# A change to a kernel

A Trainium2 kernel in raw Bass. Each change is traced through the code before it is run; then its result is given, and at the end why.

## The inputs

From the reference program:

~~~python
D_MODEL = 1024
BATCH = 1
SEQ = 512
DEPTH = 2
N_MIXERS = 2
N_MLA = (DEPTH + 1) // 2
N_HGRN = DEPTH // 2
MLA_HEADS = 8
MLA_Q_LORA = 512
MLA_KV_LORA = 256
MLA_NOPE = 128
MLA_ROPE = 64
MLA_V = 128
ROPE_BASE = 10000.0
ATTN_BLOCK = 128
HGRN_HEADS = 8
HGRN_DK = D_MODEL // HGRN_HEADS
HGRN_DV = D_MODEL // HGRN_HEADS
HGRN_CHUNK = 32
D_FF = 4 * D_MODEL
EPS = 1e-6
CHUNK = 64
Q_BLOCK = 128
A_HEADS = 8
A_LAT = 128
IDX_HEADS = 8
IDX_DIM = 64
TOPK_MAX = 256
A_Q_COLS = A_HEADS * A_LAT
A_IN_COLS = A_Q_COLS + A_LAT + IDX_HEADS * IDX_DIM + IDX_DIM + IDX_HEADS
B_HEADS = D_MODEL // 256
B_DK = D_MODEL // B_HEADS
B_DV = 2 * B_DK
B_IN_COLS = 2 * D_MODEL + 2 * (B_HEADS * B_DV)
D_FF_2 = 2816
CONV_W = 3
N_A = (DEPTH + N_MIXERS - 1) // N_MIXERS
N_B = DEPTH // N_MIXERS
_drawn_inputs = setup_inputs
def setup_inputs(seed=0):
    out = dict(first_inputs(seed))
    for name, value in second_inputs(seed + 1).items():
        if name != "x":
            out[name + "_2"] = value
    return out
def setup_inputs(seed=0):
    import zlib
    import numpy as np
    out = dict(_drawn_inputs(seed))
    spreads = {}
    factors = {'hgrn_lb_logits': 7.977,
     'norm_mix_g_2': 3.666,
     'norm_ffn_g_2': 5.184,
     'a_q_g_2': 8.0,
     'a_k_g_2': 8.0,
     'a_iq_g_2': 8.0,
     'a_ik_g_2': 8.0,
     'b_out_g_2': 8.0,
     'f_conv_b_2': 8.0}
    for name, (base, spread) in spreads.items():
        noise = np.random.default_rng([zlib.crc32(name.encode()), seed]).standard_normal(out[name].shape)
        drawn = base * np.exp(spread * noise) if base else spread * noise
        out[name] = __import__('jax').numpy.asarray(drawn.astype(out[name].dtype))
    for name, factor in factors.items():
        out[name] = (out[name] * factor).astype(out[name].dtype)
    return out
~~~

## The kernel

This version passes the check below. Parts that the changes do not touch are left out, as marked.

~~~python
from contextlib import ExitStack
import numpy as np
import concourse.bass as bass
from concourse import mybir
F32 = mybir.dt.float32
F32R = mybir.dt.float32r
I32 = mybir.dt.int32
ALU = mybir.AluOpType
ACT = mybir.ActivationFunctionType
P = 128
T = 512
TB = T // P
D = 1024
DC = D // P
# ... lines 15 to 25 left out
DSA_HEADS, DSA_LAT, IDX_HEADS, IDX_DIM = 8, 128, 8, 64
# ... lines 27 to 67 left out
    def __init__(self, sem, per=1, credit=0):
        self.sem, self.per, self.credit = sem, per, credit
    def at(self, j, i=0):
        return self.sem, i * self.per + (j + 1 + self.credit)
class Slab:
    def __init__(self, kc, units, parts):
        self.kc, self.units, self.parts = kc, units, parts
        self.loads = len(parts(0))
# ... lines 76 to 80 left out
        self.base = before.end if before else 0
# ... lines 82 to 86 left out
        self.first, at = [], 0
# ... lines 88 to 111 left out
        last = min(self.before_last, self.slabs[-1].units) if self.turns > 1 else self.before_last
# ... lines 113 to 126 left out
def program(nc, x, positions, norm_gains, mla_w_in, mla_q_norm, mla_kv_norm, mla_w_uq, mla_w_ukv, mla_w_o, hgrn_w_in,
# ... lines 128 to 130 left out
    with ExitStack() as ctx:
        def sb(name, width, dt=F32, parts=P):
# ... lines 133 to 135 left out
        def signal(name, per=1, credit=0):
            return Signal(sem(name), per, credit)
# ... lines 138 to 144 left out
        def tile(t, c, width=T):
            return t[:, bass.ds(c * width, width)]
# ... lines 147 to 150 left out
        a_hi, a_lo = sb("a_hi", DC * T, F32R), sb("a_lo", DC * T, F32R)
        g_hi, g_lo = sb("g_hi", DC * T, F32R), sb("g_lo", DC * T, F32R)
        acc = sb("acc", DC * T)
        F = sb("F", 20 * T)
# ... lines 155 to 158 left out
        ident, ones, ones_half = tab["ident"], tab["ones"], tab["ones_half"]
        inv_freq, rope_sign, eps = (tab["small"][:, k:k + 1] for k in range(3))
        zero, halves = tab["small"][:, 3:4], tab["small"][:, 4:6]
# ... lines 162 to 165 left out
        wi_tok = sb("wi_tok", TB * IDX_HEADS)
        iq_log, iq_rstd = sb("iq_log", TB * IDX_HEADS), sb("iq_rstd", TB * IDX_HEADS)
        r_log, r_square, r_col = (sb(n, TB) for n in ("r_log", "r_square", "r_col"))
# ... lines 169 to 174 left out
        tmp = [tile(F, 4), tile(F, 5)]
        psum = [ctx.enter_context(nc.psum_tensor(f"proj{b}", [P, T], F32)) for b in range(RING)]
        aux = [ctx.enter_context(nc.psum_tensor(f"aux{b}", [P, T], F32)) for b in range(4)]
        def rows(ap, width=P):
# ... lines 179 to 181 left out
        at = 0
# ... lines 183 to 223 left out
        def plain(w, k0=0, kc=DC, width=256, col=lambda i: 0):
            v = kpn(w)
            k = k0 if callable(k0) else (lambda i: k0)
            return Slab(kc, width // P, lambda i: [(0, width, v[:, bass.ds(k(i), kc), bass.ds(col(i), width)])])
        stages = []
        def stage(n, slabs):
            s = Stage(stages[-1] if stages else None, n, slabs)
            stages.append(s)
            return s
# ... lines 233 to 257 left out
        def mlp_stage(l):
            return stage(FF // D, [plain(mlp_w1[l], col=lambda i, c=c: i * D + c * 256) for c in range(4)]
                         + [plain(mlp_w2[l], k0=lambda i: i * DC, col=lambda i, c=c: c * 256) for c in range(4)])
        st_mlp = [mlp_stage(0)]
        hg_w = kpn(hgrn_w_in[0])
        st_hg = stage(HG_HEADS, [Slab(DC, 2, lambda i, a=a: [(128 * r, 128, hg_w[:, :, bass.ds(i * P + (a + r) * D, P)])
                                                            for r in range(2)]) for a in (0, 2)])
        st_hg_o = square_out(hgrn_w_o[0])
        st_mlp.append(mlp_stage(1))
        dsa_w = kpn(a_w_in_2[0])
        o1 = DSA_HEADS * DSA_LAT
# ... lines 269 to 277 stand in the diff
            up = kpn(f_w_up_2[l])
            def blocks(n, first, size):
                pairs = [Slab(DC, 2, lambda i, j=j: [(0, P, up[:, :, bass.ds(i * D + (first + j) * P, P)]),
                                                     (P, P, up[:, :, bass.ds(i * D + FF2 + (first + j) * P, P)])])
                         for j in range(size)]
                return stage(n, pairs + [plain(f_w_down_2[l], k0=lambda i: i * DC + first, kc=size,
                                               col=lambda i, c=c: c * 256) for c in range(4)])
# ... lines 285 to 288 left out
        def ret_slabs(part, h):
# ... lines 290 to 292 left out
            if part == "out":
                return [plain(b_w_out_2[0], k0=lambda i: h(i) * (RET_DV // P), kc=RET_DV // P, width=512,
                              col=lambda i, c=c: 512 * c) for c in range(2)]
            c0 = v0 if part == "v" else v0 + dv
            return [plain(w, col=lambda i, c=c: h(i) * RET_DV + c0 + 256 * c) for c in range(2)]
        this, following, final = (lambda i: i), (lambda i: i + 1), (lambda i: RET_HEADS - 1)
# ... lines 299 to 316 left out
        sq_ready, sq_used = signal("sq_ready"), signal("sq_used")
        log_ready, rstd_ready = signal("log_ready"), signal("rstd_ready")
# ... lines 319 to 321 left out
        def log_and_exp(act):
            act.preload_act_table_set("natural_log_exp_and_others")
        class Norm:
            squares = groups_done = 0
            def __init__(self, chunks, turns=1, groups=1, matrix=ones, size=None, bank=aux[0]):
                self.chunks, self.per, self.gper = chunks, chunks * groups, groups
                self.matrix, self.bank, self.size = matrix, bank, size or chunks * P
                self.base, self.gbase = Norm.squares, Norm.groups_done
                Norm.squares += turns * self.per
                Norm.groups_done += turns * groups
            def square(self, act, src, c, g=0, i=0):
                m, n = self.base + g * self.chunks + c, len(sq)
                before = m - n + 1 if c >= n else m - c
                if before > 0:
                    act.wait_ge(sq_used.sem, i * self.per + before)
                act.activation(sq[c % n], src, ACT.Square).then_inc(sq_ready.sem, 1)
            def sum(self, pe, c, g=0, i=0):
                m = self.base + g * self.chunks + c
                if c == 0 and self.gbase + g > 0:
                    pe.wait_ge(log_ready.sem, i * self.gper + self.gbase + g)
                pe.wait_ge(sq_ready.sem, i * self.per + m + 1)
                pe.matmul(self.bank[:], self.matrix[:], sq[c % len(sq)], start=c == 0,
                          stop=c == self.chunks - 1).then_inc(sq_used.sem, 1)
            def sum_tokens(self, pe, c, column, groups):
                m, n = self.base + c, groups.shape[1]
                if c == 0:
                    pe.wait_ge(log_ready.sem, self.gbase)
                pe.wait_ge(sq_ready.sem, m + 1)
                for b in range(TB):
                    k = column(b)
                    last = pe.matmul(self.bank[:, k:k + n], sq[c % 2][:, b * P:b * P + P], groups, start=True, stop=True)
                last.then_inc(sq_used.sem, 1)
            def root(self, act, g=0, i=0, users=None, to=rstd):
                n = self.gbase + g
                if n > 0:
                    act.wait_ge(rstd_ready.sem, i * self.gper + n)
                act.wait_ge(sq_used.sem, i * self.per + self.base + (g + 1) * self.chunks)
                act.activation(log_ms, self.bank[:], ACT.Ln, bias=eps, scale=1.0 / self.size).then_inc(log_ready.sem, 1)
                act.wait_ge(log_ready.sem, i * self.gper + n + 1)
                if users is not None:
                    act.wait_ge(*users)
                act.activation(to, log_ms, ACT.Exp, scale=-0.5).then_inc(rstd_ready.sem, 1)
            def ready(self, g=0, i=0):
                return rstd_ready.sem, i * self.gper + self.gbase + g + 1
        class AddedNorm(Norm):
# ... lines 367 to 369 left out
            def square(self, act, src, c):
                n = len(self.tiles)
                if c == 0 and self.tiles is sq and self.load:
                    log_and_exp(act)
                if self.base > 0 and c == 0:
                    act.wait_ge(sq_used.sem, self.base)
                if c > n:
                    act.wait_ge(sq_used.sem, self.base + c - n)
                act.activation(self.tiles[c % n] if c else self.running, src, ACT.Square).then_inc(sq_ready.sem, 1)
                if c == self.chunks - 1 and self.tiles is not sq and self.load:
                    log_and_exp(act)
            def add(self, dve, c):
# ... lines 382 to 386 left out
            def sum(self, pe):
                if self.gbase > 0:
                    pe.wait_ge(log_ready.sem, self.gbase)
                pe.wait_ge(sq_used.sem, self.base + self.chunks - 1)
                pe.matmul(self.bank[:], ones[:], self.total, start=True, stop=True).then_inc(sq_used.sem, 1)
        class LastDirect(AddedNorm):
            def add(self, dve, c):
# ... lines 394 to 398 left out
            def sum(self, pe):
                if self.gbase > 0:
                    pe.wait_ge(log_ready.sem, self.gbase)
                pe.wait_ge(sq_used.sem, self.base + self.chunks - 2)
                pe.matmul(self.bank[:], ones[:], self.total, start=True, stop=False).then_inc(sq_used.sem, 1)
                pe.wait_ge(sq_ready.sem, self.base + self.chunks)
                pe.matmul(self.bank[:], ones[:], self.tiles[(self.chunks - 1) % len(self.tiles)], start=False,
                          stop=True).then_inc(sq_used.sem, 1)
        class PairedNorm(Norm):
# ... lines 408 to 410 left out
            def square(self, act, src, c, i):
                if c == 0:
                    act.wait_ge(sq_used.sem, i * self.per + self.base)
                if c == 3:
                    act.wait_ge(sq_used.sem, i * self.per + self.base + 1)
                act.activation(sq[c % 2] if c else self.running, src, ACT.Square).then_inc(sq_ready.sem, 1)
            def add(self, dve, c, i):
# ... lines 418 to 422 left out
            def sum(self, pe, i):
                pe.wait_ge(log_ready.sem, i * self.gper + self.gbase)
                pe.wait_ge(sq_used.sem, i * self.per + self.base + 2)
                pe.matmul(self.bank[:], ones[:], self.total, start=True, stop=False).then_inc(sq_used.sem, 1)
                pe.wait_ge(sq_ready.sem, i * self.per + self.base + 4)
                pe.matmul(self.bank[:], ones[:], sq[1], start=False, stop=True).then_inc(sq_used.sem, 1)
# ... lines 429 to 442 left out
        def open_unit(pe, st, j, i):
            pe.wait_ge(lo_split, st.done(j, i))
            if st.base + j >= RING:
                pe.wait_ge(bank_free[st.bank(j)], st.uses(j, i))
        def unit_chunk(pe, st, j, k, kc, hi, lo, k0=0):
            r = st.bank(j)
            w = slice(k * P, k * P + P)
            xh, xl = tile(hi, k0 + k), tile(lo, k0 + k)
            pe.matmul(psum[r][:], w_hi[r][:, w], xh, start=k == 0, stop=False)
            pe.matmul(psum[r][:], w_hi[r][:, w], xl, start=False, stop=False)
            last = pe.matmul(psum[r][:], w_lo[r][:, w], xh, start=False, stop=k == kc - 1)
            if k == kc - 1:
                last.then_inc(unit_done, 1)
        def unit(pe, st, j, kc, hi, lo, i=0, k0=0, ready=None):
            open_unit(pe, st, j, i)
            for k in range(kc):
                if ready:
                    pe.wait_ge(*ready(k))
                unit_chunk(pe, st, j, k, kc, hi, lo, k0)
# ... lines 462 to 487 left out
        def arrived(eng, st, j, i=0):
            eng.wait_ge(unit_done, st.done(j, i))
            return psum[st.bank(j)]
        def taken(st, j):
            return bank_free[st.bank(j)], 1
        def emptied(eng, st, j, i=0):
            eng.wait_ge(bank_free[st.bank(j)], st.uses(j, i) + 1)
# ... lines 495 to 519 left out
            def sum_in_unit(self, pe, st, j, hi, lo):
                open_unit(pe, st, j, 0)
                for k in range(DC):
                    if k == DC // 2:
                        self.norm.sum(pe)
                    unit_chunk(pe, st, j, k, DC, hi, lo)
# ... lines 526 to 536 left out
                        dve.scalar_tensor_tensor(tmp[c % 2], tile(acc, c), gain("norm", self.gain_at + c), rstd,
                                                 ALU.mult, ALU.mult).then_inc(self.scaled.sem, 1)
# ... lines 539 to 542 left out
        class Attention:
# ... lines 544 to 605 left out
            def act(self, act, i, out_hi):
                for s in range(self.n + 5):
# ... lines 608 to 612 left out
                    if s < self.n:
                        w, r = self.keys(s), slice(s % RING, s % RING + 1)
                        act.wait_ge(*self.biased.at(s, i))
                        act.activation(self.pr[s % RING][:, 0:w], self.pr[s % RING][:, 0:w], ACT.Exp,
                                       bias=(row_bias if self.row_scale else row_min)[:, r],
                                       scale=self.row_scale(s)[1] if self.row_scale else -1.0,
# ... lines 619 to 623 left out
        def causal(table, b):
            return tab[table][:, (TB - 1 - b) * P:T]
# ... lines 626 to 629 left out
        pre_mla = LateNorm("norm", 0, tile(F, 12), sq + [tmp[0]] + [tile(F, 8 + k) for k in range(4)], load=True)
# ... lines 631 to 649 left out
        class Mlp:
            def __init__(self, l):
                self.l, self.st = l, st_mlp[l]
                self.pre = LateNorm("norm", 32 * l + 16, tile(F, 8), [tile(F, 10 + k) for k in range(DC - 1)])
# ... lines 654 to 658 left out
            def pe(self, pe):
                def block(i, first):
# ... lines 661 to 666 left out
                    for m in range(DC):
                        unit(pe, self.st, DC + m, DC, g_hi, g_lo, i,
                             ready=(lambda k: self.split.low.at(k, i)) if m == 0 else None)
# ... lines 670 to 718 left out
        class OutProj:
# ... lines 720 to 728 left out
            def pe(self, pe, ready, begun=0):
                if begun:
                    pe.wait_ge(*ready(DC - 1))
# ... lines 732 to 736 left out
            def act(self, act):
                for m in range(DC):
                    bank = arrived(act, self.st, m)
                    self.post.norm.square(act, bank[:], m)
                    act.copy(tile(acc, m), bank[:]).then_inc(*taken(self.st, m))
# ... lines 742 to 749 left out
        pre_hg = LateNorm("norm", 32, tile(F, 7), [tile(F, 10 + k) for k in range(DC - 1)])
# ... lines 751 to 767 left out
        hg_u, hg_state_ready = signal("hg_u"), signal("hg_state_ready", HG_N - 1)
        hg_o, hg_y = signal("hg_o"), signal("hg_y", credit=1)
        n_hg = Norm(1, turns=HG_HEADS, bank=aux[1])
# ... lines 771 to 773 left out
        mlp.append(Mlp(1))
        pre_dsa = LateNorm("mix", 0, tile(F, 14), [tile(F, 6 + k) for k in range(DC - 1)])
        dsa_factor = tile(F, 15)
# ... lines 777 to 795 stand in the diff
        n_dq = Norm(DSA_TURN, groups=DSA_HEADS // DSA_TURN, size=DSA_LAT, bank=aux[2])
        q_ln_ready, q_rough_ready = (signal(f"q_{n}_ready", DSA_HEADS // DSA_TURN) for n in ("ln", "rough"))
        q_step = signal("q_step", 5)
        at_dsa = [Attention(DSA_TURN, 1, DSA_SCALE, [tile(F, k) for k in (10, 11, 18, 19)], sq,
                            lambda t, g=g: (q_rstds[:, g * DSA_COLS + t:g * DSA_COLS + t + 1],
                                            q_rstd_neg[:, g * DSA_COLS + t:g * DSA_COLS + t + 1]))
# ... lines 802 to 808 stand in the diff
                self.pre = LateNorm("ffn", DC * l, tile(F, 14), load=l == 1)
                self.u = [[tile(F, 6 + 2 * s + r) for r in range(2)] for s in range(2)]
                self.x = [[aux[2 * s + r][:] for r in range(2)] for s in range(2)]
                self.parts = []
                for k, (st, first, size) in enumerate(st_ffn[l]):
                    self.parts.append((st, first, size, Split(size, st.turns), shared("ffn_tap2", 2 * size, st.turns),
                                       shared("ffn_tap1", 2 * size, st.turns), shared("ffn_tap0", 2 * size, st.turns),
                                       shared("ffn_silu", size, st.turns)))
                self.last = st_ffn[l][-1]
            def h_at(self, c):
                st, _, size = self.last
# ... lines 820 to 834 left out
            def act(self, act, h_at):
                self.pre.act(act, h_at)
                l = self.l
                for st, first, size, split, tap2, tap1, tap0, silu in self.parts:
                    def block(i):
                        for j in range(size):
                            for s in range(2):
# ... lines 842 to 844 left out
                                act.activation(u, self.x[s][j % 2], ACT.Identity, bias=conv_col(l, 3, c),
                                               scale=conv_col(l, 2, c)).then_inc(tap2.sem, 1)
# ... lines 847 to 850 left out
                            act.copy(tile(g_hi, j), self.x[1][j % 2]).then_inc(split.high.sem, 1)
                    turns(act, st.turns, block)
            def dve(self, dve, then=None):
                dve.wait_ge(*self.pre.norm.ready())
# ... lines 855 to 910 left out
        def _(sp):
# ... lines 912 to 933 left out
            for b in range(TB):
                sp.wait_ge(*out_ready.at(2 * b + 1))
                sp.dma_start(out.rearrange("a t d -> (a t) d")[b * P:b * P + P, :], acc[:, b * D:b * D + D]).then_inc(stored, 16)
            sp.wait_ge(stored, 16 * TB)
# ... lines 938 to 943 stand in the diff
                        pool.wait_ge(loaded[st.slot(q)], st.loaded(q, i))
                        v = raw_view(st.slot(q), s)
                        for m in range(s.units):
                            j = st.first[q] + m
                            r = st.bank(j)
                            if st.base + j >= RING:
# ... lines 950 to 954 left out
                            nothing = zero.rearrange("p (a b) -> p a b", a=1)
# ... lines 956 to 958 left out
                                               ALU.subtract).then_inc(hi_split, 1)
                            pool.wait_ge(hi_split, st.done(j, i))
                            if n:
# ... lines 962 to 967 stand in the diff
            act.dma_start(pos_i.bitcast(I32), positions.partition_broadcast(P)).then_inc(first_in, 16)
            for k in FIRST_TABLES:
# ... lines 970 to 985 left out
            act.activation(lb[:, DC:3 * DC], lb[:, DC:3 * DC], ACT.Exp).then_inc(lb_exp.sem, 1)
# ... lines 987 to 996 left out
            def mla_heads(st, i):
                for a in range(2):
                    for j, dst in ((0, qn[2 * a]), (1, qn[2 * a + 1]), (3, kn[2 * a]), (4, vT[0]), (5, kn[2 * a + 1]), (6, vT[1])):
                        j += PAIR * a
                        bank = arrived(act, st, j)
                        act.copy(dst, bank[:]).then_inc(*taken(st, j))
                        if j in V_AFTER:
                            hh = V_AFTER[j]
                            act.wait_ge(*v_turned.at(hh, i))
                            act.copy(vtok[hh], aux[2 + hh % 2][:]).then_inc(v_ready.sem, 1)
# ... lines 1007 to 1015 left out
            def hg_gates(i):
# ... lines 1017 to 1019 left out
                act.activation(hg_logf, hg_f, ACT.Ln).then_inc(hg_logf_ready.sem, 1)
                log_and_exp(act)
                act.wait_ge(*hg_d_ready.at(0, i))
                act.activation(hg_e[0], hg_d, ACT.Exp).then_inc(hg_e_ready.sem, 1)
                act.activation(hg_e[1], hg_d, ACT.Exp, scale=-1.0).then_inc(hg_e_ready.sem, 1)
                act.activation(hg_e[2], hg_b, ACT.Exp).then_inc(hg_e_ready.sem, 1)
                act.wait_ge(*hg_d2_ready.at(0, i))
                act.activation(hg_e[3], hg_d2, ACT.Exp).then_inc(hg_e_ready.sem, 1)
            def hg_turned(i):
                act.wait_ge(*hg_v_turned.at(0, i))
                act.copy(hg_v, aux[2][:]).then_inc(hg_v_ready.sem, 1)
                act.wait_ge(*hg_k_turned.at(0, i))
                act.copy(hg_kT, aux[1][:]).then_inc(hg_kT_ready.sem, 1)
# ... lines 1033 to 1044 left out
            log_and_exp(act)
            hg_turned(HG_HEADS - 1)
            hg_normed(HG_HEADS - 1)
# ... lines 1048 to 1074 stand in the diff
                act.wait_ge(sq_used.sem, n_dq.base + (g + 1) * DSA_TURN)
                act.wait_ge(*r_factors.at(0))
                for b in range(TB):
                    last = act.activation(act_block(q_ms[:], g, b), act_block(aux[2], g, b), ACT.Identity, bias=eps,
                                          scale=r_square[:, b:b + 1])
                last.then_inc(log_ready.sem, 1)
                act.wait_ge(log_ready.sem, n_dq.gbase + g + 1)
# ... lines 1082 to 1109 stand in the diff
            ffn[0].act(act, lambda c: (bank_free[st_dsa_o.bank(c)], st_dsa_o.uses(c) + 1))
            pre_ret.act(act, ffn[0].h_at)
            def ret_head(st, i, h, last):
                for m in range(RV):
                    act.wait_ge(*ret_v_turned.at(m, h))
                    act.copy(ret_vtok.rearrange("p (b e) -> p b e", b=TB)[:, :, m * P:(m + 1) * P],
# ... lines 1116 to 1121 left out
                for m in range(RV):
                    act.wait_ge(*ret_o.at(m, h))
                    n_ret.square(act, aux[2 + m % 2][:], m, h)
                    act.copy(ret_raw[m], aux[2 + m % 2][:]).then_inc(ret_raw_ready.sem, 1)
# ... lines 1126 to 1136 left out
        def _(dve):
# ... lines 1138 to 1208 left out
            def rotate(st, j, dst, done):
                bank = arrived(dve, st, j)
                dve.tensor_tensor(tmp[0], bank[:], rope_cos, ALU.mult)
                for r in range(0, P, MLA_ROPE // 2):
                    here = slice(r, r + MLA_ROPE // 2)
                    other = r ^ (MLA_ROPE // 2)
                    last = dve.tensor_tensor(tmp[1][here, :], bank[other:other + MLA_ROPE // 2, :], rope_sin[here, :], ALU.mult)
# ... lines 1216 to 1232 left out
                at_mla.dve(dve, i, lambda t: causal("causal", t % TB), lambda hh: tile(a_lo, i * MLA_TURN + hh),
                           lambda hh: tile(a_hi, i * MLA_TURN + hh))
# ... lines 1235 to 1276 left out
            def hg_states(i):
# ... lines 1278 to 1282 left out
                for n in range(HG_N - 1):
# ... lines 1284 to 1287 left out
                    else:
                        dve.wait_ge(*hg_state_ready.at(n - 1, i))
                        last = (n + 1) * HG_CHUNK - 1
                        dve.scalar_tensor_tensor(state(n + 1), state(n), hg_dec[:, last:last + 1], u,
                                                 ALU.mult, ALU.add).then_inc(hg_state_ready.sem, 1)
            def hg_after(i):
                dve.wait_ge(*n_hg.ready(0, i))
                dve.scalar_tensor_tensor(tmp[1], aux[0][:], gain("hg_o", 0), rstd, ALU.mult, ALU.mult).then_inc(hg_y.sem, 1)
# ... lines 1296 to 1298 left out
                dve.tensor_tensor(tmp[0], tmp[1], hg_gate, ALU.mult).then_inc(s_hg.whole.sem, 1)
# ... lines 1300 to 1310 left out
            mlp[1].dve(dve, pre_dsa)
            pre_dsa.adds(dve)
            dve.wait_ge(*pre_dsa.norm.ready())
# ... lines 1314 to 1335 stand in the diff
            by_block = lambda t, g: t[:, g * DSA_COLS:(g + 1) * DSA_COLS].rearrange("p (c b) -> p c b", b=TB)
            each_head = lambda t: t.rearrange("p (c b) -> p c b", c=1).to_broadcast([P, DSA_TURN, TB])
            def q_refine(g):
# ... lines 1339 to 1344 left out
                dve.tensor_scalar(q_work[:, s], q_work[:, s], -0.5, 1.5, ALU.mult, ALU.add).then_inc(q_step.sem, 1)
# ... lines 1346 to 1350 left out
                dve.wait_ge(*q_step.at(4, g))
                dve.tensor_scalar(q_rstd_neg[:, s], q_rstds[:, s], -1.0, None, ALU.mult).then_inc(rstd_ready.sem, 1)
                dve.wait_ge(*n_dq.ready(g))
# ... lines 1354 to 1362 stand in the diff
                        q_refine(0)
                    dve.max(top8[:], score)
                    dve.drain()
                    dve.match_replace(score, top8[:], score, GONE)
                    dve.drain()
                dve.tensor_scalar(score, score, GONE / 2, NEG, ALU.is_gt, ALU.mult).then_inc(dsa_bias_ready.sem, 1)
                if b == 1:
                    dve.wait_ge(*n_key.ready())
                    dve.scalar_tensor_tensor(dsa_kT, dsa_cT, qk_gain[:], rstd, ALU.mult, ALU.mult).then_inc(key_ready.sem, 1)
# ... lines 1372 to 1377 left out
            for m in range(DC):
                bank = arrived(dve, st_dsa_o, m)
                dve.tensor_tensor(tile(hT, m), bank[:], tile(hT, m), ALU.add).then_inc(*taken(st_dsa_o, m))
# ... lines 1381 to 1384 left out
            dve.wait_ge(*pre_ret.norm.ready())
# ... lines 1386 to 1389 left out
            def ret_rotate(st, j, i, h):
                s_ret.free(dve, 0, h)
                for s, dst in ((0, ret_q), (1, ret_k)):
# ... lines 1393 to 1397 left out
                    dve.tensor_tensor(tmp[0], p1[:], ret_sin[:], ALU.mult).then_inc(ret_part.sem, 1)
                    dve.tensor_tensor(tmp[1], p0[:], ret_sin[:], ALU.mult).then_inc(*taken(st, u0))
                    dve.tensor_tensor(dst[1], p1[:], ret_cos[:], ALU.mult).then_inc(*taken(st, u1))
                    dve.wait_ge(*ret_part.at(2 * s + 1, h))
                    dve.tensor_tensor(dst[0], dst[0], tmp[0], ALU.subtract).then_inc(ret_qk_ready.sem, 1)
                    emptied(dve, st, u1, i)
                    dve.tensor_tensor(dst[1], tmp[1], dst[1], ALU.add).then_inc(ret_qk_ready.sem, 1)
# ... lines 1405 to 1467 left out
        def _(pe):
# ... lines 1469 to 1494 left out
            def mla_heads(st, i):
                for j in range(st.per):
# ... lines 1497 to 1501 left out
                    else:
                        unit(pe, st, j, MLA_KV // P, g_hi, g_lo, k0=4,
                             ready=(lambda k: s_c.low.at(4 + k)) if j == 3 else None)
# ... lines 1505 to 1513 left out
                def score(t, o, w):
# ... lines 1515 to 1594 left out
            n_hg.sum(pe, 0, 0, HG_HEADS - 2)
# ... lines 1596 to 1599 left out
            hg_output(HG_HEADS - 1)
            n_hg.sum(pe, 0, 0, HG_HEADS - 1)
            out_hg.early(pe, (3,), hg_ready)
# ... lines 1603 to 1664 stand in the diff
                if g == 0 and t == 2:
                    for q in range(DSA_HEADS - RING, DSA_HEADS):
                        emptied(pe, st_dsa, Q0 + q)
                if g == 0 and t == 3:
                    pe.wait_ge(log_ready.sem, n_dq.gbase + DSA_HEADS // DSA_TURN)
                hh, b = g * DSA_TURN + t // TB, t % TB
                return pe.matmul(o[:, 0:w], tile(acc, hh)[:, b * P:b * P + P], dsa_kT[:, 0:w], start=True, stop=True)
            for g in range(DSA_HEADS // DSA_TURN):
# ... lines 1673 to 1726 left out
            def ret_out(st, j, i, h, paired=False):
                if paired:
                    unit_pair(pe, st, j, RV, g_hi, g_lo, i, lambda k: s_ret.low.at(k, h))
                for m in range(2 if paired else 0, DC):
                    unit(pe, st, j + m, RV, g_hi, g_lo, i,
                         ready=(lambda k: s_ret.low.at(k, h)) if m == 0 else None)
# ... lines 1733 to 1770 left out
~~~

## The check

Each version is built for the chip and then run in the instruction-level simulator with its race detector on. The run must end, and the outputs must be finite and agree with the reference within bounds. A version can fail by a data race, a semaphore race, a deadlock, NaN or inf, wrong values, a read of memory that it has not written, or a refusal by the build. The simulator fills memory that was never written with NaN and refuses most reads of bytes that still belong to an earlier tile. The race detector takes semaphore waits and drains, with what follows from them, as order. Queue order serves between TensorE's matmuls and transposes, except in the row-tile case below; on another engine it does not order a compute instruction's write after an earlier compute instruction's read, whatever the distance. It also counts as data races, when nothing orders them, two engines on one PSUM bank and 32-partition quadrant, reads included; two matmuls from different row tiles of one tiling mode into one bank and quadrant; and two Pool instructions in which different Q7 cores both read or both write the same 16 partitions, the cores being counted from each operand's start partition. A wait on an engine's compute instruction covers its earlier compute instructions. Most reads of SBUF or PSUM bytes last written under another tensor's name are refused, padding included.

## Change 1, to the kernel above

~~~diff
--- before.py
+++ after.py
@@ -269,9 +269,12 @@
         o2 = o1 + DSA_LAT
         o3 = o2 + IDX_HEADS * IDX_DIM
         IDX_KW = IDX_DIM + IDX_HEADS
-        st_dsa = stage(1, [plain(a_w_in_2[0], col=lambda i, c=c: o2 + 256 * c) for c in range(2)] + [
-            Slab(DC, 2, lambda i: [(0, IDX_KW, dsa_w[:, :, o3:o3 + IDX_KW]), (IDX_KW, P - IDX_KW, dsa_w[:, :, o3:o3 + P - IDX_KW]),
-                                   (P, P, dsa_w[:, :, o1:o2])])]
+        st_dsa = stage(1, [
+            plain(a_w_in_2[0], col=lambda i: o2),
+            plain(a_w_in_2[0], width=P, col=lambda i: o2 + 2 * P),
+            Slab(DC, 1, lambda i: [(0, IDX_KW, dsa_w[:, :, o3:o3 + IDX_KW]), (IDX_KW, P - IDX_KW, dsa_w[:, :, o3:o3 + P - IDX_KW])]),
+            plain(a_w_in_2[0], width=P, col=lambda i: o2 + 3 * P),
+            plain(a_w_in_2[0], width=P, col=lambda i: o1)]
             + [plain(a_w_in_2[0], col=lambda i, c=c: 256 * c) for c in range(4)])
         st_dsa_o = square_out(a_w_out_2[0])
         def ffn_stages(l):
@@ -777,19 +780,20 @@
         idx_q, idx_k = [tile(F, 6 + c) for c in range(4)], tile(F, 10)
         idx_keys = [idx_k, tile(F, 14)]
         dsa_cT, dsa_kT, dsa_c = tile(F, 11), tile(F, 12), tile(F, 13)
-        dsa_bias = [tile(F, 14 + b) for b in range(TB)]
-        idx_rel = [tile(F, 18), tile(F, 19)]
-        wiT = tile(F, 19)
-        IK_UNIT, C_UNIT = 4, 5
-        n_iq = Norm(IDX_HEADS // 2, size=IDX_DIM, bank=aux[1])
+        dsa_bias = [None, tmp[0], tile(F, 16), tile(F, 17)]
+        idx_rel = [tile(F, 18), tile(F, 19), tile(acc, 6), tile(acc, 7)]
+        wiT = tile(F, 16)
+        IQ_UNIT, IK_UNIT, C_UNIT = (0, 1, 2, 4), 3, 5
+        r_cols, wi_cols, iq_cols = (aux[3][:, k:k + n] for k, n in ((0, TB), (32, TB * IDX_HEADS), (64, TB * IDX_HEADS)))
+        n_iq = Norm(3, size=IDX_DIM, bank=aux[3])
         n_ik = Norm(1, matrix=ones_half, size=IDX_DIM)
+        n_iq_last = Norm(1, size=IDX_DIM, bank=aux[3])
         n_key = Norm(1, bank=aux[2])
         idx_ready, key_ready = signal("idx_ready", 2), signal("key_ready")
         c_turned, c_ready = signal("c_turned"), signal("c_ready")
-        wi_turned, wi_ready, wi_scaled = signal("wi_turned"), signal("wi_ready"), signal("wi_scaled")
+        wi_ready, wi_scaled = signal("wi_ready"), signal("wi_scaled")
         r_sums, r_ready, r_factors = (signal(n) for n in ("r_sums", "r_ready", "r_factors"))
-        rel_ready, rel_taken, weighted, scored = (signal(n) for n in ("rel_ready", "rel_taken", "weighted", "scored"))
-        idx_w = [tile(F, 4 * TB + k, P) for k in range(2)]
+        rel_ready, rel_taken, rel_scaled, rel_added = (signal(n) for n in ("rel_ready", "rel_taken", "rel_scaled", "rel_added"))
         dsa_bias_ready = signal("dsa_bias_ready")
         DSA_TURN = 4
         DSA_COLS = DSA_TURN * TB
@@ -802,7 +806,7 @@
                   for g in range(DSA_HEADS // DSA_TURN)]
         REL = [(b, h) for b in range(1, TB) for h in range(IDX_HEADS)]
         Q0 = 6
-        Q_AFTER = [range(0, 1), range(1, 3), range(3, 8)]
+        REL_SPLIT = {9: 2, 11: 3}
         class Ffn:
             def __init__(self, l):
                 self.l = l
@@ -938,6 +942,16 @@
         @block.gpsimd
         def _(pool):
             pool.wait_ge(first_in, FIRST_IN)
+            def rel_sums(b):
+                w = (b + 1) * P
+                for h in range(IDX_HEADS):
+                    r = (b - 1) * IDX_HEADS + h
+                    pool.wait_ge(*rel_scaled.at(r - IDX_HEADS))
+                    if h:
+                        pool.wait_ge(*rel_added.at(r - 1))
+                    pool.tensor_tensor(dsa_bias[b][:, 0:w], idx_rel[r % 4][:, 0:w],
+                                       dsa_bias[b][:, 0:w] if h else causal("admissible", b),
+                                       ALU.add).then_inc(rel_added.sem, 1)
             for st in stages:
                 def split(i):
                     for q, s in enumerate(st.slabs):
@@ -962,6 +976,8 @@
                                 pool.tensor_tensor(lo[:, 0:n], src[:, 0:n], hi[:, 0:n].bitcast(F32), ALU.subtract)
                             pool.tensor_tensor(lo[:, n:], src[:, n:], hi[:, n:].bitcast(F32),
                                                ALU.subtract).then_inc(lo_split, 1)
+                            if st is st_dsa and j in REL_SPLIT:
+                                rel_sums(REL_SPLIT[j])
                 turns(pool, st.turns, split)
         @block.scalar
         def _(act):
@@ -1048,27 +1064,51 @@
             out_hg.act(act)
             mlp[1].act(act, post_hg.added.at)
             pre_dsa.act(act, mlp[1].post.added.at, dsa_factor)
-            for g in range(4):
-                emptied(act, st_dsa, g)
+            by_head = lambda t, h0, h1: t.rearrange("p (b h) -> p b h", b=TB)[:, :, h0:h1]
+            def iq_root(n, h0, h1):
+                act.wait_ge(sq_used.sem, n.base + n.chunks)
+                act.activation(by_head(iq_log[:], h0, h1), by_head(iq_cols, h0, h1), ACT.Ln, bias=eps,
+                               scale=1.0 / IDX_DIM).then_inc(log_ready.sem, 1)
+                act.wait_ge(log_ready.sem, n.gbase + 1)
+                act.activation(by_head(iq_rstd[:], h0, h1), by_head(iq_log[:], h0, h1), ACT.Exp,
+                               scale=-0.5).then_inc(rstd_ready.sem, 1)
+            def rel_relu(r):
+                w = (REL[r][0] + 1) * P
+                if r >= 4:
+                    act.wait_ge(*rel_added.at(r - 4))
+                act.wait_ge(*rel_ready.at(r))
+                act.activation(idx_rel[r % 4][:, 0:w], aux[r % 2][:, 0:w], ACT.Relu).then_inc(rel_taken.sem, 1)
+            def rel_scale(r):
+                b, h = REL[r]
+                w, c = (b + 1) * P, b * IDX_HEADS + h
+                if r == IDX_HEADS:
+                    act.wait_ge(*wi_scaled.at(0))
+                act.wait_ge(*rel_taken.at(r))
+                act.activation(idx_rel[r % 4][:, 0:w], idx_rel[r % 4][:, 0:w], ACT.Identity, bias=zero,
+                               scale=wi_tok[:, c:c + 1]).then_inc(rel_scaled.sem, 1)
+            for g in range(3):
+                emptied(act, st_dsa, IQ_UNIT[g])
                 n_iq.square(act, idx_q[g], g)
+                if g == 1:
+                    act.wait_ge(*r_sums.at(0))
+                    act.activation(r_log[:], r_cols, ACT.Ln, bias=eps, scale=1.0 / D).then_inc(r_ready.sem, 1)
             emptied(act, st_dsa, IK_UNIT)
             n_ik.square(act, idx_k, 0)
-            act.wait_ge(*r_sums.at(0))
-            act.activation(r_log[:], aux[3][:, 0:TB], ACT.Ln, bias=eps, scale=1.0 / D).then_inc(r_ready.sem, 1)
-            act.wait_ge(sq_used.sem, n_iq.base + n_iq.chunks)
-            act.activation(iq_log[:], aux[1][:, 0:TB * IDX_HEADS], ACT.Ln, bias=eps,
-                           scale=1.0 / IDX_DIM).then_inc(log_ready.sem, 1)
-            act.wait_ge(log_ready.sem, n_iq.gbase + 1)
-            act.activation(iq_rstd[:], iq_log[:], ACT.Exp, scale=-0.5).then_inc(rstd_ready.sem, 1)
-            act.wait_ge(*wi_turned.at(0))
-            act.copy(wi_tok[:], aux[3][:, 0:TB * IDX_HEADS]).then_inc(wi_ready.sem, 1)
+            iq_root(n_iq, 0, 6)
+            act.copy(wi_tok[:], wi_cols).then_inc(wi_ready.sem, 1)
             n_ik.root(act)
+            emptied(act, st_dsa, IQ_UNIT[3])
+            n_iq_last.square(act, idx_q[3], 0)
+            rel_relu(0)
+            rel_relu(1)
+            iq_root(n_iq_last, 6, 8)
+            for r in range(2, IDX_HEADS):
+                rel_relu(r)
             act.wait_ge(*r_ready.at(0))
             act.activation(r_square[:], r_log[:], ACT.Exp, scale=-1.0).then_inc(r_ready.sem, 1)
             act.activation(r_col[:], r_log[:], ACT.Exp, scale=-0.5).then_inc(r_ready.sem, 1)
             emptied(act, st_dsa, C_UNIT)
             n_key.square(act, dsa_cT, 0)
-            act.wait_ge(*wi_scaled.at(0))
             act_block = lambda t, g, b: t[:, g * DSA_COLS:(g + 1) * DSA_COLS].rearrange("p (c b) -> p c b", b=TB)[:, :, b:b + 1]
             def q_root(g):
                 s = slice(g * DSA_COLS, (g + 1) * DSA_COLS)
@@ -1082,28 +1122,32 @@
                 act.activation(q_log[:, s], q_ms[:, s], ACT.Ln).then_inc(q_ln_ready.sem, 1)
                 act.wait_ge(*q_ln_ready.at(g))
                 act.activation(q_rough[:, s], q_log[:, s], ACT.Exp, scale=-0.5).then_inc(q_rough_ready.sem, 1)
-            for r, (b, h) in enumerate(REL):
-                w = (b + 1) * P
-                if r >= 2:
-                    act.wait_ge(*weighted.at(r - 2))
-                c = b * IDX_HEADS + h
-                act.activation(idx_w[r % 2], ident[:], ACT.Identity, bias=zero, scale=wi_tok[:, c:c + 1])
-                act.wait_ge(*rel_ready.at(r))
-                act.activation(idx_rel[r % 2][:, 0:w], aux[r % 2][:, 0:w], ACT.Relu).then_inc(rel_taken.sem, 1)
-                if r == IDX_HEADS // 2:
+            def q_take(q):
+                bank = arrived(act, st_dsa, Q0 + q)
+                n_dq.square(act, bank[:], q % DSA_TURN, q // DSA_TURN)
+                if q == 6:
+                    act.wait_ge(*rel_added.at(len(REL) - 1))
+                act.copy(tile(acc, q), bank[:]).then_inc(*taken(st_dsa, Q0 + q))
+            for h in range(IDX_HEADS):
+                rel_relu(IDX_HEADS + h)
+                rel_scale(IDX_HEADS + h)
+                if h == 4:
                     act.wait_ge(*c_turned.at(0))
                     act.copy(dsa_c, aux[2][:]).then_inc(c_ready.sem, 1)
-                if r == IDX_HEADS - 1:
-                    act.preload_act_table_set("natural_log")
-                    n_key.root(act, users=idx_ready.at(1))
-                    log_and_exp(act)
-                if h == IDX_HEADS - 1:
-                    for q in Q_AFTER[b - 1]:
-                        bank = arrived(act, st_dsa, Q0 + q)
-                        n_dq.square(act, bank[:], q % DSA_TURN, q // DSA_TURN)
-                        act.copy(tile(acc, q), bank[:]).then_inc(*taken(st_dsa, Q0 + q))
-                        if q == DSA_TURN:
-                            q_root(0)
+            act.preload_act_table_set("natural_log")
+            n_key.root(act, users=idx_ready.at(1))
+            log_and_exp(act)
+            q_take(0)
+            q_take(1)
+            for h in range(IDX_HEADS):
+                rel_relu(2 * IDX_HEADS + h)
+                rel_scale(2 * IDX_HEADS + h)
+                if h == 3:
+                    q_take(2)
+            for q in range(3, DSA_HEADS):
+                q_take(q)
+                if q == DSA_TURN:
+                    q_root(0)
             q_root(1)
             for g in range(DSA_HEADS // DSA_TURN):
                 at_dsa[g].act(act, 0, lambda hh, g=g: tile(g_hi, g * DSA_TURN + hh))
@@ -1314,22 +1358,33 @@
             def dsa_take(g, dst):
                 bank = arrived(dve, st_dsa, g)
                 dve.tensor_tensor(dst, bank[:], dsa_factor, ALU.mult).then_inc(*taken(st_dsa, g))
-            for g in range(4):
-                dsa_take(g, idx_q[g])
+            for g in range(3):
+                dsa_take(IQ_UNIT[g], idx_q[g])
             bank = arrived(dve, st_dsa, IK_UNIT)
             for r in range(2):
                 there = slice(r * IDX_DIM, (r + 1) * IDX_DIM)
                 dve.tensor_tensor(idx_k[there, :], bank[0:IDX_DIM, :], dsa_factor[there, :], ALU.mult)
             dve.scalar_tensor_tensor(wiT[0:IDX_HEADS, :], bank[IDX_DIM:IDX_KW, :], IDX_SCALE, dsa_factor[0:IDX_HEADS, :],
                                      ALU.mult, ALU.mult).then_inc(*taken(st_dsa, IK_UNIT))
-            dsa_take(C_UNIT, dsa_cT)
-            dve.wait_ge(*wi_ready.at(0))
-            dve.wait_ge(*n_iq.ready())
-            dve.tensor_tensor(wi_tok[:], wi_tok[:], iq_rstd[:], ALU.mult).then_inc(wi_scaled.sem, 1)
             dve.wait_ge(*n_ik.ready())
             for r in (1, 0):
                 dve.scalar_tensor_tensor(idx_keys[r], idx_k, iqk_halves[:, r:r + 1], rstd, ALU.mult,
                                          ALU.mult).then_inc(idx_ready.sem, 1)
+            dsa_take(IQ_UNIT[3], idx_q[3])
+            dve.wait_ge(*wi_ready.at(0))
+            dve.wait_ge(*n_iq_last.ready())
+            dve.tensor_tensor(wi_tok[:], wi_tok[:], iq_rstd[:], ALU.mult).then_inc(wi_scaled.sem, 1)
+            dve.wait_ge(*wi_scaled.at(0))
+            for h in range(IDX_HEADS):
+                dve.wait_ge(*rel_taken.at(h))
+                if h:
+                    dve.wait_ge(*rel_added.at(h - 1))
+                c = IDX_HEADS + h
+                dve.scalar_tensor_tensor(dsa_bias[1][:, 0:2 * P], idx_rel[h % 4][:, 0:2 * P], wi_tok[:, c:c + 1],
+                                         dsa_bias[1][:, 0:2 * P] if h else causal("admissible", 1), ALU.mult,
+                                         ALU.add).then_inc(rel_added.sem, 1)
+                if h == 5:
+                    dsa_take(C_UNIT, dsa_cT)
             dve.wait_ge(*r_ready.at(2))
             dve.tensor_scalar(r_square[:], r_square[:], 1.0 / DSA_LAT, None, ALU.mult).then_inc(r_factors.sem, 1)
             dve.wait_ge(*r_factors.at(0))
@@ -1354,9 +1409,7 @@
             for b in range(1, TB):
                 w = (b + 1) * P
                 score = dsa_bias[b][:, 0:w]
-                dve.wait_ge(*weighted.at(b * IDX_HEADS - 1))
-                dve.tensor_tensor(score, aux[3][:, 0:w], causal("admissible", b), ALU.add).then_inc(scored.sem, 1)
-                dve.wait_ge(*scored.at(b - 1))
+                dve.wait_ge(*rel_added.at(b * IDX_HEADS - 1))
                 rounds = TOPK // 8
                 for n in range(rounds):
                     if b == TB - 1 and n == rounds - 2:
@@ -1603,62 +1656,71 @@
             out_hg.pe(pe, hg_ready, 4)
             mlp[1].pe(pe)
             units_together(pe, st_dsa, range(3), pre_dsa, 0)
-            pre_dsa.sum_in_unit(pe, st_dsa, 3, a_hi, a_lo)
+            pre_dsa.sum_in_unit(pe, st_dsa, IK_UNIT, a_hi, a_lo)
             for b in range(TB):
-                last = pe.matmul(aux[3][:, b:b + 1], pre_dsa.norm.total[:, b * P:b * P + P], ones[:, 0:1], start=True, stop=True)
+                last = pe.matmul(r_cols[:, b:b + 1], pre_dsa.norm.total[:, b * P:b * P + P], ones[:, 0:1], start=True, stop=True)
             last.then_inc(r_sums.sem, 1)
-            def iq_sums(cs):
-                for c in cs:
-                    n_iq.sum_tokens(pe, c, lambda b: b * IDX_HEADS + 2 * c, halves)
-            open_unit(pe, st_dsa, IK_UNIT, 0)
-            for k in range(DC):
-                if k == DC // 2:
-                    iq_sums((0, 1))
-                unit_chunk(pe, st_dsa, IK_UNIT, k, DC, a_hi, a_lo)
-            iq_sums((2, 3))
-            open_unit(pe, st_dsa, C_UNIT, 0)
-            for k in range(DC):
-                if k == DC // 2:
-                    pe.wait_ge(*r_ready.at(0))
-                    emptied(pe, st_dsa, IK_UNIT)
-                    for b in range(TB):
-                        last = pe.transpose(aux[3][:, b * IDX_HEADS:(b + 1) * IDX_HEADS], wiT[0:IDX_HEADS, b * P:b * P + P],
-                                            ident[0:IDX_HEADS, 0:IDX_HEADS])
-                    last.then_inc(wi_turned.sem, 1)
-                    n_ik.sum(pe, 0)
-                unit_chunk(pe, st_dsa, C_UNIT, k, DC, a_hi, a_lo)
-            pe.wait_ge(*idx_ready.at(1))
             def q_sums(c):
                 if c == DSA_TURN:
                     pe.wait_ge(log_ready.sem, n_dq.gbase + 1)
                 n_dq.sum_tokens(pe, c, lambda b: c * TB + b, ones[:, 0:1])
-            def weigh(r):
+            def rel_score(r):
                 b, h = REL[r]
                 w = (b + 1) * P
-                pe.wait_ge(*rel_taken.at(r))
-                if h == 0 and b >= 2:
-                    pe.wait_ge(*scored.at(b - 2))
-                pe.matmul(aux[3][:, 0:w], idx_w[r % 2], idx_rel[r % 2][:, 0:w], start=h == 0,
-                          stop=h == IDX_HEADS - 1).then_inc(weighted.sem, 1)
-            for r, (b, h) in enumerate(REL):
-                w = (b + 1) * P
+                if r >= 2:
+                    pe.wait_ge(*rel_taken.at(r - 2))
                 pe.matmul(aux[r % 2][:, 0:w], idx_q[h // 2][:, b * P:b * P + P], idx_keys[h % 2][:, 0:w],
                           start=True, stop=True).then_inc(rel_ready.sem, 1)
-                if h:
-                    weigh(r - 1)
-                if r == IDX_HEADS // 2:
+            open_unit(pe, st_dsa, IQ_UNIT[3], 0)
+            for k in range(DC):
+                if k == 2:
+                    pe.wait_ge(*r_ready.at(0))
+                    emptied(pe, st_dsa, IK_UNIT)
+                    for b in range(TB):
+                        pe.transpose(wi_cols[:, b * IDX_HEADS:(b + 1) * IDX_HEADS],
+                                     wiT[0:IDX_HEADS, b * P:b * P + P], ident[0:IDX_HEADS, 0:IDX_HEADS])
+                    for c in range(3):
+                        n_iq.sum_tokens(pe, c, lambda b, c=c: 64 + b * IDX_HEADS + 2 * c, halves)
+                if k == 5:
+                    n_ik.sum(pe, 0)
+                unit_chunk(pe, st_dsa, IQ_UNIT[3], k, DC, a_hi, a_lo)
+            open_unit(pe, st_dsa, C_UNIT, 0)
+            for k in range(DC):
+                unit_chunk(pe, st_dsa, C_UNIT, k, DC, a_hi, a_lo)
+                if k == 2:
+                    pe.wait_ge(*idx_ready.at(1))
+                if k == 3:
+                    emptied(pe, st_dsa, IQ_UNIT[3])
+                    pe.wait_ge(*wi_ready.at(0))
+                    n_iq_last.sum_tokens(pe, 0, lambda b: 64 + b * IDX_HEADS + 6, halves)
+                if k >= 2:
+                    rel_score(k - 2)
+            rel_score(6)
+            rel_score(7)
+            open_unit(pe, st_dsa, Q0, 0)
+            for k in range(DC):
+                unit_chunk(pe, st_dsa, Q0, k, DC, a_hi, a_lo)
+                rel_score(IDX_HEADS + k)
+                if k == 4:
                     emptied(pe, st_dsa, C_UNIT)
                     turn_block(pe, aux[2], dsa_cT).then_inc(c_turned.sem, 1)
-                if h == IDX_HEADS - 1:
-                    weigh(r)
-                if r == IDX_HEADS - 1:
+            open_unit(pe, st_dsa, Q0 + 1, 0)
+            for k in range(DC):
+                if k == 2:
                     pe.wait_ge(*c_ready.at(0))
                     n_key.sum(pe, 0)
-                if h == IDX_HEADS - 1:
-                    for q in Q_AFTER[b - 1]:
-                        unit(pe, st_dsa, Q0 + q, DC, a_hi, a_lo)
-                        if q:
-                            q_sums(q - 1)
+                unit_chunk(pe, st_dsa, Q0 + 1, k, DC, a_hi, a_lo)
+            q_sums(0)
+            for q in (2, 3):
+                open_unit(pe, st_dsa, Q0 + q, 0)
+                for k in range(DC):
+                    unit_chunk(pe, st_dsa, Q0 + q, k, DC, a_hi, a_lo)
+                    if k % 2:
+                        rel_score(2 * IDX_HEADS + (q - 2) * (DC // 2) + k // 2)
+                q_sums(q - 1)
+            for q in range(4, DSA_HEADS):
+                unit(pe, st_dsa, Q0 + q, DC, a_hi, a_lo)
+                q_sums(q - 1)
             q_sums(DSA_HEADS - 1)
             pe.wait_ge(*key_ready.at(0))
             def dsa_score(g, t, o, w):
~~~

### Trace

1. The diff in order.
 - Slabs: `st_dsa` units become iq0, iq1, iq2, ik+wi, iq3, c, then eight q units (j = 6..13).
 - Buffers: `dsa_bias[1]` is F4, [2] F16, [3] F17. `idx_rel` has four tiles, F18, F19, acc 6 and acc 7. `wiT` is F16. `aux[3]` is cut into `r_cols`, `wi_cols` and `iq_cols`.
 - Norms and semaphores: `n_iq` shrinks to 3 chunks and `n_iq_last` is new. `rel_scaled` and `rel_added` replace `weighted` and `scored`.
 - Pool: `rel_sums(2)` runs after the split of j=9, and `rel_sums(3)` after j=11.
 - ACT: `rel_relu`, `rel_scale`, `iq_root`, `q_take`.
 - DVE: takes reordered, with a block-1 sum of eight steps into F4.
 - PE: scores spread among the unit chunks, and no `weigh` matmuls.

2. Slab widths. Slab sizes 256, 128, 128, 128, 128 columns give units 2,1,1,1,1 = 6, so `Q0 = 6` still holds. `IQ_UNIT = (0, 1, 2, 4)` names o2+0, +128, +256 and +384. IK is 3 and C is 5, matching o3 and o1. Consistent.

3. `aux[3]`: are PE and ACT ever in it together? PE writes `r_cols` and increments `r_sums`. ACT reads them and increments `r_ready`. PE waits `r_ready.at(0)` before the transposes and the three `n_iq` sums. ACT then waits `sq_used` for three sums, which covers the earlier transposes, and reads `iq_cols` and `wi_cols`. PE's `n_iq_last` sum waits `wi_ready.at(0)`. ACT's last Ln waits `sq_used`. The columns are 0..3, 32..63 and 64..95. Each transpose and sum is a single start matmul that accumulates nothing, so cleared bits do no harm. The bank is clean.

4. Norm counters. With group base G: `n_iq` G, `n_ik` G+1, `n_iq_last` G+2, `n_key` G+3. ACT does `iq_root(n_iq)`, `n_ik.root`, `iq_root(n_iq_last)`, then `n_key.root`, the same order. `n_ik.sum` waits log_ready >= G+1, which the first `iq_root` supplies while PE is at k=5. PE's k=2 block needs three squares and the IK take, besides `r_ready.at(0)`. Square 2 waits for the use of square 0, whose sum needs `r_ready.at(0)`, issued at g == 1. No cycle.

5. Can pool blocking the splits deadlock? `rel_sums(2)` needs `rel_scaled` up to r=15. Scores 8..15 sit inside unit j=6, already split. ACT at r=12 needs `rel_added.at(8)`, pool's first sum, which needs only `rel_scale(8)`. `c_turned` comes at Q0 k=4, after score 12, and the C take comes from DVE after h=5. Scores 16..23 sit in units 8 and 9, also split before pool reaches `rel_sums(3)` at j=11. Units 10 to 12 need banks freed by `q_take(0)` to `q_take(2)`, which come before or inside the last rel loop. No cycle is seen.

6. Operand legality. The Pool op takes SBUF operands only, F16/F17, the rel tiles and a table, and the skill's ban on GpSimd in PSUM is kept. `acc` 6 and 7 are rewritten by `q_take(6)` and `q_take(7)` only after `rel_added.at(23)`. F16 holds `wiT` until PE's transposes. Pool's first F16 write follows a rel score that depends on `idx_ready` and later PE instructions, so it is ordered.

7. Rel tile reuse on the first trips. `rel_relu(4)` waits rel_added >= 1, DVE's h=0 read of F18. `rel_relu(7)` waits 4. Up to here only DVE increments `rel_added`, provided pool has not started.

8. Who can increment `rel_added`, and when? DVE does steps 0..7, values 1..8. Pool does 8..23. Pool's r=8 executes:
 - `pool.wait_ge(*rel_scaled.at(r - IDX_HEADS))`, rel_scaled >= 1
 - `if h:` is false, so no wait on `rel_added`
 - the add, then `.then_inc(rel_added.sem, 1)`.
 Does anything order that increment after DVE's eighth?

9. Following `rel_scale(8)` back. ACT runs `rel_relu(7)`, `emptied(act, st_dsa, C_UNIT)`, `n_key.square`, `rel_relu(8)`, `rel_scale(8)`. `emptied` on C_UNIT is met by `dsa_take(C_UNIT, dsa_cT)`, which DVE issues at `if h == 5`, after step 5. So DVE steps 0..5 are complete and rel_added >= 6. `rel_relu(8)` waits `rel_added.at(4)` = 5, which adds nothing. `rel_scale(8)` waits `wi_scaled` and its own `rel_taken`. Neither covers DVE steps 6 or 7.

10. Does PE or the pool's own position supply the order? `rel_score(8)` waits `rel_taken.at(6)`, an ACT increment, and opening Q0 needs only a bank freed long before. The first PE wait on DVE in that unit is `emptied(pe, st_dsa, C_UNIT)` at k=4, which again covers only step 5. Pool's split of j=9 depends on weights loaded and on a weight slot free; a use of that slot by an earlier unit is a PE event. Part of the guard is in lines 950 to 954, left out, but the printed dependencies of the split show no link to DVE step 6 or 7.

11. The values. With rel_added = 6, DVE step 6 passes `rel_added.at(5)` and is running. Pool r=8 may finish first: 7. DVE step 7 then meets `dve.wait_ge(*rel_added.at(h - 1))`, >= 7, through pool's increment, while step 6 may not have finished writing `dsa_bias[1]`. The skill page on VectorE says a same-engine read after write without the semaphore is unsafe. ACT's `rel_relu(10)`, waiting >= 7 to overwrite `idx_rel[2]` that step 6 reads, has the same ambiguity.

12. The same counter later. DVE's selection for block 1 waits `rel_added.at(7)` = 8, which seven DVE steps plus pool's one also meet. Pool h=1 waits 9, which needs all eight DVE steps and its own first, so from there the count is unambiguous. At b=3, h=0, pool's own previous sum is its only competitor, and the waits for 17 onward have one source.

13. Weighing. Banks, norm counts and progress all hold. The exposed place is one counter with two incrementing engines and no handover between DVE step 7 and pool step 8. The detector should report that a wait at 7 or 8 can be met by different increments. A data race on F4 or `acc` 6 is the consequence of the same gap. The forecast is a semaphore race.

Verdict before the run: it fails with a semaphore race (chance of passing: 6 in 100).

### Result

The version failed with a semaphore race.

~~~text
SemaphoreRace: Pool (I-1541) increments semaphore 187:rel_added from 8 to 9 and is not ordered after DVE (I-6230)'s wait for it >= 7, which can be met by DVE (I-6227) (incremented it to 7) and also by this update: on hardware the wait may pass after either.
~~~

## Trying a fix

Steps 8 to 11 found this: Pool's increment from 8 to 9 is r = 8, and DVE's wait for >= 7 is its h = 7. Skipping Pool's wait at h == 0 sets it off. Pool needs >= 8 there; r = 16 follows Pool's own increment.

~~~diff
--- before.py
+++ after.py
@@ -948,6 +948,5 @@
                     r = (b - 1) * IDX_HEADS + h
                     pool.wait_ge(*rel_scaled.at(r - IDX_HEADS))
-                    if h:
-                        pool.wait_ge(*rel_added.at(r - 1))
+                    pool.wait_ge(*rel_added.at(r - 1))
                     pool.tensor_tensor(dsa_bias[b][:, 0:w], idx_rel[r % 4][:, 0:w],
                                        dsa_bias[b][:, 0:w] if h else causal("admissible", b),
~~~

Pool's r = 8 now waits for rel_added >= 8, which only DVE's eight increments can supply, so its own increment follows everything that the waits at 8 or below count. DVE's last steps need rel_taken up to 8, from relus that need no Pool sum, so no cycle appears. At r = 16 Pool waits on itself. The remaining risk is another fault hidden behind the reported one, in the moved tiles or left-out lines. Chance of passing: 85 in 100.

The patched version passed the check.

The pass bears out the missing wait as the cause; the patched version was not run on a chip. Pool's first increment now follows all eight DVE increments, so the fault is cured. Given up is the overlap of Pool's first block-2 sum with DVE's steps 6 and 7: they write different tiles, so that order serves only the count. From r = 9 on, the wait stands as before, except at r = 16: there it is new and asks only for Pool's own previous increment.

## Why change 1 failed

For a wait for at least a count, where each increment is 1 as here, an increment that it did not count is safe only when ordered after the wait, or after the increments that it counted. Before the change the two counters that the running sum used had one incrementing engine each: `weighted` PE, `scored` DVE.

On a chip, step 7 passing early would read `dsa_bias[1]` behind step 6. Whether timing ever exposes it is unclear (not run).

The trace in hindsight. Steps 8 to 11 decided it, and their conclusions hold: two sources for `rel_added`, Pool's start traced back to DVE step 5 only, and the exposed wait named. The message's count is a later one than step 11's; the code allows both orders. Step 10 left lines 950 to 954 open, and the result settles that nothing there ordered Pool behind DVE step 7. Step 10 is wrong that opening Q0 needs only a bank: `open_unit` also waits for `lo_split`. Pool's own earlier split of that unit meets that wait, and the result shows that it gives no order behind DVE step 7 either. The `aux[3]` order of step 3 stands in lines that the patched version keeps. In step 5, Pool's first sum had of its own only the wait for `rel_scale(8)`; in the patched version it also needs DVE step 7, which waits for no Pool sum, so progress holds. Step 5's bank count rests on a left-out value of `RING`. The early overwrite by `rel_relu(10)` in step 11 is gone too: its wait for 7 can now be met by DVE's increments alone.

To carry over. When a running sum is handed from one engine to another on one counter that each step raises by 1, check, for each wait on the first engine's counts, that the second engine's first increment is ordered after that wait or after the increments that it counts. A wait on the first engine's last increment gives this for all of them; where neither order holds (here for the waits for 7 and 8), the wrong update can meet the wait.
